# A change to a kernel

A Trainium2 kernel in raw Bass. Each change is traced through the code before it is run; then its result is given, and at the end why.

## The inputs

From the reference program:

~~~python
D_MODEL = 1024
BATCH = 1
SEQ = 512
DEPTH = 1
ATTN_HEADS = 8
HEAD_DIM = 64
ATTN_WIDTH = ATTN_HEADS * HEAD_DIM
MOBA_BLOCK = 256
MOBA_TOPK = 3
MOBA_QCHUNK = 128
REL_BUCKETS = 32
REL_MAX_DISTANCE = 2048
GMLP_WIDTH = D_MODEL // 2
GMLP_GROUPS = 8
GMLP_GROUP_DIM = GMLP_WIDTH // GMLP_GROUPS
GMLP_CHUNK = 128
PEER_HEADS = 8
PEER_NKEYS = 128
PEER_EXPERTS = PEER_NKEYS * PEER_NKEYS
PEER_QDIM = 128
PEER_HALF = PEER_QDIM // 2
PEER_TOPK = 16
PEER_TOKCHUNK = 128
IN_WIDTH = 3 * ATTN_WIDTH + 2 * GMLP_WIDTH + 2 * D_MODEL
NORM_EPS = 1e-6
NEG_INF = -1e30
kernel_name = "hybrid_moba_gmlp_peer_block"
_drawn_inputs = setup_inputs
def setup_inputs(seed: int = 0) -> dict:
    key = jax.random.key(seed)
    ks = jax.random.split(key, 24)
    f32 = jnp.float32
    L = DEPTH
    def nrm(k, shape, scale):
        return jax.random.normal(k, shape, f32) * scale
    return {
        "x": nrm(ks[0], (BATCH, SEQ, D_MODEL), 1.0),
        "c": nrm(ks[1], (BATCH, D_MODEL), 1.0),
        "ada_w": nrm(ks[2], (L, D_MODEL, 6 * D_MODEL), 0.5 * D_MODEL ** -0.5),
        "ada_b": nrm(ks[3], (L, 6 * D_MODEL), 0.02),
        "pre_g1": 1.0 + nrm(ks[4], (L, D_MODEL), 0.02),
        "post_g1": 1.0 + nrm(ks[5], (L, D_MODEL), 0.02),
        "w_in": nrm(ks[6], (L, D_MODEL, IN_WIDTH), D_MODEL ** -0.5),
        "gmlp_ln_g": 1.0 + nrm(ks[7], (L, GMLP_WIDTH), 0.02),
        "gmlp_ln_b": nrm(ks[8], (L, GMLP_WIDTH), 0.02),
        "gmlp_w_s": nrm(ks[9], (L, GMLP_GROUPS, GMLP_CHUNK, GMLP_CHUNK), GMLP_CHUNK ** -0.5),
        "gmlp_b_s": 1.0 + nrm(ks[10], (L, GMLP_GROUPS, GMLP_CHUNK), 0.02),
        "rel_bias": nrm(ks[11], (REL_BUCKETS, ATTN_HEADS), 0.5),
        "w_branch_attn": nrm(ks[12], (L, ATTN_WIDTH, D_MODEL), ATTN_WIDTH ** -0.5),
        "w_branch_gmlp": nrm(ks[13], (L, GMLP_WIDTH, D_MODEL), GMLP_WIDTH ** -0.5),
        "w_out": nrm(ks[14], (L, D_MODEL, D_MODEL), D_MODEL ** -0.5),
        "pre_g2": 1.0 + nrm(ks[15], (L, D_MODEL), 0.02),
        "post_g2": 1.0 + nrm(ks[16], (L, D_MODEL), 0.02),
        "peer_w_query": nrm(ks[17], (L, D_MODEL, PEER_HEADS * PEER_QDIM), D_MODEL ** -0.5),
        "peer_sub_keys": nrm(ks[18], (L, 2, PEER_NKEYS, PEER_HALF), PEER_HALF ** -0.5),
        "peer_u": nrm(ks[19], (L, PEER_EXPERTS, D_MODEL), D_MODEL ** -0.5),
        "peer_v": nrm(ks[20], (L, PEER_EXPERTS, D_MODEL), D_MODEL ** -0.5),
    }
def setup_inputs(seed=0):
    import zlib
    import numpy as np
    out = dict(_drawn_inputs(seed))
    spreads = {}
    factors = {'gmlp_ln_g': 3.466, 'gmlp_ln_b': 3.648, 'gmlp_b_s': 2.87, 'post_g2': 8.0}
    for name, (base, spread) in spreads.items():
        noise = np.random.default_rng([zlib.crc32(name.encode()), seed]).standard_normal(out[name].shape)
        drawn = base * np.exp(spread * noise) if base else spread * noise
        out[name] = jnp.asarray(drawn.astype(out[name].dtype))
    for name, factor in factors.items():
        out[name] = (out[name] * factor).astype(out[name].dtype)
    return out
~~~

## The kernel

This version passes the check below. Parts that the changes do not touch are left out, as marked.

~~~python
from contextlib import ExitStack
import math
import numpy as np
import concourse.bass as bass
from concourse import mybir
P = 128
D = 1024
S = 512
NT = S // P
KD = D // P
HALF = 512
H, DH = 8, 64
# ... lines 13 to 57 left out
DT = NT - 1
EX = P // 2
DS = DT * P - EX
# ... lines 61 to 64 left out
BEGUN = 2
# ... lines 66 to 71 left out
def begun_early(n, c):
    return isinstance(n, int) and n == 0 and c < BEGUN
def split(n, c):
    return computed(n, c) - BEGUN
# ... lines 76 to 152 left out
def build(nc, x, c, ada_w, ada_b, rows_g, w_in, ln_gb, w_s, b_s, rel, w_branch, w_out, w_query, keys,
  u_exp, u_by_key, v_exp, hot, ident_in, anti_in, out):
    bias_dram = nc.dram_tensor("bias_scratch", [H, 2 * S], F32, kind="Internal").ap()
    ctx = ExitStack()
    with ctx:
        def sb(name, shape, dt=F32):
            return ctx.enter_context(nc.sbuf_tensor(name, shape, dt))
        def sem(name):
            return ctx.enter_context(nc.semaphore(name))
# ... lines 162 to 236 left out
        h2_hi = at("h2_hi", split_at, [P, KD, DS], F32R)
        h2_lo = at("h2_lo", split_at + 10, [P, KD, DS], F32R)
        picksT = at("picksT", 178.5, [P, 3, DS])
# ... lines 240 to 254 left out
        w_row = at("w_row", 131.5, [P, STEP, DS])
# ... lines 256 to 259 left out
        gel = at("gel", 169.5, [P, 2, DS])
        gated = at("gated", 172.5, [P, 2, DS])
        g_both = at("g_both", 177, [P, 2, DS, 2], F32R)
# ... lines 263 to 266 left out
        a_out = [at(f"a_out{s}", 28 + 1.25 * s, [P, DS]) for s in range(3)]
        a_early = at("a_early", 32.5, [P, DS])
        h2T_kept = at("h2T_kept", 0, [P, KD, DS])
        gel_begun = [at(f"gel_begun{c}", 12 + 1.25 * c, [P, DS]) for c in range(BEGUN)]
# ... lines 271 to 279 left out
        def y_bank(t, f):
            return (banks[2 * t + f] if t < DT - 1 else banks[6 + f])[:, :]
# ... lines 282 to 302 left out
        banks = [ctx.enter_context(nc.psum_tensor(f"bank{i}", [P, HALF], F32)) for i in range(8)]
        bank_full = [sem(f"bank_full{i}") for i in range(8)]
        bank_free = [sem(f"bank_free{i}") for i in range(8)]
        def bank(*job):
            return banks[PLACES[job][0]]
# ... lines 308 to 344 left out
        w_full, w_staged, picks_copied = sem("w_full"), sem("w_staged"), sem("picks_copied")
# ... lines 346 to 352 left out
        u_hi_done, u_lo_done, v_hi_done, v_lo_done, a_full, gel_done, gated_done, g_hi_done, g_lo_done, v_done = (
            sem(n) for n in ("u_hi_done", "u_lo_done", "v_hi_done", "v_lo_done", "a_full", "gel_done",
# ... lines 355 to 370 left out
        ALL_GROUPS = DS // 4
# ... lines 372 to 382 left out
        a_dram = nc.dram_tensor("a_scratch", [N_RUN, P, DS], F32, kind="Internal").ap()
# ... lines 384 to 409 left out
        def _(sp):
# ... lines 411 to 481 left out
            def load_gates(q, b):
                sp.dma_start(w_row[:, q, 0:DS - EX].rearrange("p (t n) -> p t n", t=SPLIT), w_rows[b]).then_inc(w_row_in[q], 16)
# ... lines 484 to 499 left out
            sp.dma_start(h2T_kept, h2T[:, :, 0:DS]).then_inc(x_saved, 16)
# ... lines 501 to 549 left out
        def _(pool):
# ... lines 551 to 637 left out
            pool.wait_ge(a_full, BEGUN)
            gather_v(0, 0)
            pool.wait_ge(gated_done, BEGUN)
# ... lines 641 to 662 left out
        def _(pe):
# ... lines 664 to 866 left out
            def spread(g, place, ones, gates):
# ... lines 868 to 872 left out
                for j in range(4):
                    last = pe.matmul(banks[6 + place % 2][:, j * P:(j + 1) * P], ones[:, j], gates[:, j],
                                     start=True, stop=True)
                last.then_inc(w_full, 1)
            def first_ahead(k, part):
                o = banks[4 + k % 2][:, 0:DS]
# ... lines 879 to 882 left out
                for d in (2 * part, 2 * part + 1):
                    last = pe.matmul(o, u_early[k % 4][:, d], h2T[:, d, 0:DS], start=(d == 0), stop=(d == KD - 1))
# ... lines 885 to 902 left out
            def first_begun(c, part):
                o = banks[4 + c][:, 0:DS]
# ... lines 905 to 910 left out
                if part == 3:
                    last.then_inc(a_full, 1)
# ... lines 913 to 927 left out
            def first(n, c):
# ... lines 929 to 932 left out
                if not isinstance(j, int) or j >= 2:
                    pe.wait_ge(gel_done, j - 1)
                o = banks[6 + r][:, 0:DS]
# ... lines 936 to 939 left out
                last.then_inc(a_full, 1)
            def second(n, c):
# ... lines 942 to 945 left out
                both = g_both[:, r, DS - EX:DS].rearrange("p t a -> p (t a)")
                for f in range(2):
                    o, half = banks[2 * (DT - 1) + f][:, :], slice(f * HALF, (f + 1) * HALF)
# ... lines 949 to 952 left out
                for t in range(DT - 1):
                    hi, lo = (g_both[:, r, t * P:(t + 1) * P, a] for a in range(2))
                    for f in range(2):
                        o, half = banks[2 * t + f][:, :], slice(f * HALF, (f + 1) * HALF)
# ... lines 957 to 965 left out
            first(0, BEGUN)
            for c in range(RUN):
                if c >= BEGUN:
# ... lines 969 to 979 left out
            pe.wait_ge(gel_done, NK)
            pe.wait_ge(v_rows_used[1], N_STEP)
            for f in range(2):
                half = slice(f * HALF, (f + 1) * HALF)
                pe.matmul(banks[6 + f][EX:P, :], fold[:, 1], acc_x[:, half], start=True, stop=True)
                pe.wait_ge(parts_copied, f + 1)
                pe.matmul(banks[6 + f][0:EX, :], fold[:, 0], y_parts[:, half], start=True, stop=True).then_inc(folded, 1)
        @block.scalar
        def _(act):
# ... lines 989 to 1020 left out
            def out_of_banks(b):
                for j in range(4):
# ... lines 1023 to 1028 left out
                    else:
                        act.activation((zu, zv)[b - 3][:, j, :], o[:, :], ACT.Gelu_apprx_tanh).then_inc(done, 1)
# ... lines 1031 to 1157 left out
            def picks_across(t):
                o = take(act, "kT", t)
                n = min(P, DS - t * P)
# ... lines 1161 to 1179 left out
            h2_across(2)
            x_squares(3)
            query(2, 0)
            def stage(g, r, t, at_token):
                act.wait_ge(w_full, g + 1)
                o = banks[6 + r][:, :].rearrange("p (t b) -> p b t", t=4)
                tokens = slice(at_token, at_token + 4) if isinstance(at_token, int) else bass.ds(at_token, 4)
                act.activation(staged[t][:, :, tokens], o, ACT.Copy).then_inc(w_staged, 1)
            def late_hots(m, t):
                n = m + (EARLY - EARLY // 4 + t * DS_GROUPS // 4 + 1)
                for j in range(4):
                    ins = act.activation(late_apart[:, j], lane, ACT.Abs,
                                         bias=picksT[:, 0, bass.ds(m * 16 + (t * P + 12 + j), 1)], scale=-1.0)
                ins.then_inc(apart_done, 1)
                act.wait_ge(apart_done, n)
                act.activation(hot1[3], late_apart, ACT.Relu, bias=one, scale=-1.0).then_inc(hot1_act, 1)
            def stages(t, lo, hi):
                with act.Fori(lo, hi) as m:
                    for r in range(4):
                        stage(m * 4 + (t * DS_GROUPS + r), r % 2, t, m * 16 + 4 * r)
                        if r == 0:
                            late_hots(m, t)
            def first_hots(g):
                r = g % 2
                if g >= 2:
                    act.wait_ge(w_full, g - 1)
                if g >= 1:
                    act.wait_ge(hot1_act, g)
                for j in range(4):
                    at_t = slice(4 * g + j, 4 * g + j + 1)
                    ins = act.activation(apart[:, j], lane, ACT.Abs, bias=picksT[:, 0, at_t], scale=-1.0)
                ins.then_inc(apart_done, 1)
                act.wait_ge(apart_done, g + 1)
                act.activation(first_hot1[r], apart, ACT.Relu, bias=one, scale=-1.0).then_inc(hot1_act, 1)
            act.wait_ge(h2_ready, NT)
            act.wait_ge(sq_ready, sq[0])
            multiplied(act, *group("y"))
            act.wait_ge(pool_const, 2)
            stored(act, ("kT", 0))
            first_hots(0)
            first_hots(1)
            query(2, 1)
            h2_across(3)
            for g in range(EARLY):
                stage(g, g % 2, 0, 4 * g)
                if g in AHEAD_OUT:
                    k = AHEAD_OUT[g]
                    act.wait_ge(a_early_full, k + 1)
                    if k >= 3:
                        act.wait_ge(a_saved, 16 * (k - 2))
                    act.activation(a_out[k % 3], banks[4 + k % 2][:, 0:DS], ACT.Copy).then_inc(a_copied, 1)
                if g + 2 < EARLY:
                    first_hots(g + 2)
                step, t, n = WITH_GROUP[g] if g < len(WITH_GROUP) else (None, 0, 0)
                if step == "query" and n in (3, 7):
                    query(t, n // 4)
                elif step == "match":
                    match_keys(t)
                if g == 14:
                    gates_exp(1)
                if g == 26:
                    gates_exp(2)
            act.wait_ge(h2x_in, 32)
            act.activation(h2_hi, h2T[:, :, 0:DS], ACT.Copy).then_inc(h2_hi_done, 1)
            gates_exp(3)
            picks_across(1)
            picks_across(2)
            act.wait_ge(a_saved, 16 * N_RUN)
            stages(0, EARLY // 4, DS_GROUPS // 4)
            act.wait_ge(h2_lo_done, 1)
            act.wait_ge(x_saved, 16 * (NT + 1))
            act.wait_ge(ex_in, 64)
            multiplied(act, ("kT", 1), *group("pq"))
            stages(1, 0, DS_GROUPS // 4)
            act.wait_ge(w_stored[0], 16)
            def u_high(n, c):
                if is_ahead(c):
                    return
                j, q, r = n * RUN + c, c % STEP, c % 2
                act.wait_ge(u_raw_in[q], 16 * u_turn(n, c))
# ... lines 1260 to 1268 stand in the diff
                act.wait_ge(v_raw_in[q], 16 * turn(n, c))
                if not isinstance(j, int) or j >= 2:
                    act.wait_ge(v_done, j - 1)
                act.activation(v_hi[:, r], v_raw[:, q], ACT.Copy).then_inc(v_hi_done, 1)
            def half_gates(n, c):
                j, q = n * RUN + c, c % STEP
                at_j = slice(j, j + 1) if isinstance(j, int) else bass.ds(j, 1)
                act.activation(w_row[:, q, DS - EX:DS], staged[SPLIT][:, at_j].rearrange("p o t -> p (o t)"), ACT.Copy)
            def block_step(n, c):
                b, r = n * RUN + c, c % 2
                if not begun_early(n, c):
                    if is_ahead(c):
                        act.wait_ge(a_early_in, n * 16 + 16)
                    else:
                        act.wait_ge(a_full, computed(n, c + 1))
                    if not isinstance(b, int) or b >= 2:
                        act.wait_ge(gated_done, b - 1)
                    act.activation(gel[:, r], a_early if is_ahead(c) else banks[6 + r][:, 0:DS], ACT.Gelu_apprx_tanh)\
                        .then_inc(gel_done, 1)
                if not isinstance(b, int) or 0 < b and b + 2 < NK:
                    u_high(n, c + 2)
                act.wait_ge(gated_done, b + 1)
                if not isinstance(b, int) or b >= 2:
                    act.wait_ge(v_done, b - 1)
                act.activation(g_both[:, r, :, 0], gated[:, r], ACT.Copy).then_inc(g_hi_done, 1)
                if not isinstance(b, int) or b + 1 < NK:
                    half_gates(n, c + 1)
                    v_high(n, c + 1)
# ... lines 1297 to 1308 stand in the diff
                    if c % STEP == 1:
                        own_gelu(n * (RUN // STEP) + c // STEP)
            run(0)
            with act.Fori(1, N_RUN - 1) as n:
                run(n)
            run(N_RUN - 1)
            act.wait_ge(v_rows_used[1], N_STEP)
            act.wait_ge(sq_ready, sq[0])
            act.activation(junk3, acc0, ACT.Square, accum_out=y_sq[:, 2 * DT:2 * DT + 1]).then_inc(y_squared, 1)
            act.wait_ge(y_full, 1)
            for f in range(2):
                act.activation(y_parts[:, f * HALF:(f + 1) * HALF], banks[2 * (DT - 1) + f][:, :], ACT.Copy)\
                    .then_inc(parts_copied, 1)
            for t in range(DT):
                if t < DT - 1:
                    act.wait_ge(y_full, t + 2)
                for f in range(2):
                    if t == DT - 1:
                        act.wait_ge(folded, f + 1)
                    act.wait_ge(y_squared, 2 * t + f + 1)
                    act.activation(junk3[:, 0:HALF], y_bank(t, f), ACT.Square,
                                   accum_out=y_sq[:, 2 * t + f:2 * t + f + 1]).then_inc(y_squared, 1)
        @block.vector
        def _(dve):
            chain = [0]
            def link(ins):
                chain[0] += 1
                ins.then_inc(dve_chain, 1)
                dve.wait_ge(dve_chain, chain[0])
            dve.wait_ge(cond_exp, 1)
            link(dve.tensor_scalar(scol, ecol, 1.0, None, ALU.add))
            link(dve.reciprocal(scol, scol))
            link(dve.tensor_tensor(scol, scol, ccol, ALU.mult))
            dve.memset(ones, 1.0).then_inc(cond_ready, 1)
            o = take(dve, "colT")
            dve.tensor_copy(ada_b_col[:, 0:KD], o[:, 0:KD])
            dve.tensor_scalar(ada_b_col[:, KD:2 * KD], o[:, KD:2 * KD], 1.0, None, ALU.add)
            dve.tensor_copy(gain1_col, o[:, 2 * KD:3 * KD]).then_inc(free("colT"), 1)
            stored(dve, ("colT",))
            def plus_bias(b):
                o = take(dve, "ada", b)
                half = mod(b // 2)[:, (b % 2) * HALF:(b % 2 + 1) * HALF]
                dve.tensor_tensor(half, o[:, :], half, ALU.add).then_inc(free("ada", b), 1)
            def with_gain(row):
                n, one, by = {2: (0, 0.0, ALU.add), 4: (1, 1.0, ALU.add), 5: (2, math.sqrt(D), ALU.mult)}[row]
                stored(dve, ("ada", 2 * row), ("ada", 2 * row + 1))
                dve.wait_ge(gains_in, 16)
                dve.scalar_tensor_tensor(mod(row), mod(row), one, gains[:, n], by, ALU.mult).then_inc(mods_ready, 1)
            def chunks(b):
                n = ADA_ORDER.index(b)
                s = sums[:, n % 2]
                if n >= 2:
                    a = ADA_ORDER[n - 2]
                    multiplied(dve, ("col", a) if a < ADA_COLS else ("ada", a))
                w = ada_landed(dve, b, 0)
                ins = dve.tensor_scalar(s, w[:, 0, :], scol[:, 0:1], None, ALU.mult)
                for k in range(1, KD):
                    link(ins)
                    if k == 4:
                        ada_landed(dve, b, 1)
                    ins = dve.scalar_tensor_tensor(s, w[:, k, :], scol[:, k:k + 1], s, ALU.mult, ALU.add)
                ins.then_inc(chunks_summed, 1)
            def column(b):
                o = take(dve, "col", b)
                at_b = slice(4 * (b % 2), 4 * (b % 2) + 4)
                if b < 2:
                    link(dve.tensor_tensor(shift_col[:, at_b], o[:, 0:4], ada_b_col[:, 0:KD][:, at_b], ALU.add))
                else:
                    link(dve.tensor_tensor(scale_col[:, at_b], o[:, 0:4], ada_b_col[:, KD:2 * KD][:, at_b], ALU.add))
                    link(dve.tensor_tensor(scale_col[:, at_b], scale_col[:, at_b], gain1_col[:, at_b], ALU.mult))
                dve.nop().then_inc(free("col", b), 1)
            def rows_scaled(q):
                for k in (2 * q, 2 * q + 1):
                    ins = dve.tensor_scalar(xnT[:, k], xnT[:, k], scale_col[:, k:k + 1], shift_col[:, k:k + 1],
                                            ALU.mult, ALU.add)
                ins.then_inc(h_scaled, 1)
            def rows_low(q):
                dve.wait_ge(h_hi_done, q + 1)
                dve.wait_ge(h_scaled, q + 1)
                two = slice(2 * q, 2 * q + 2)
# ... lines 1389 to 1644 left out
                settled()
            def divide(t):
                dve.wait_ge(expd_ready, t + 1)
                heads = expd[t].rearrange("p (h k) -> p h k", h=PH)
                tick(dve.tensor_reduce(esum, heads, AX, ALU.add))
                settled()
                tick(dve.reciprocal(einv, esum))
                settled()
                dve.tensor_tensor(picks[t][:, 2, :].rearrange("p (h k) -> p h k", h=PH), heads,
                                  einv.unsqueeze(2).to_broadcast([P, PH, TOPK]), ALU.mult).then_inc(picks_ready, 1)
            x_step(0)
            h2_step(0)
            x_step(1)
            h2_step(1)
            multiplied(dve, *group("mT"))
            dve.wait_ge(h2_ready, 2)
            pick(0)
            x_step(2)
            divide(0)
            multiplied(dve, *[("h2T", t, f) for t in range(2) for f in range(2)])
            pick(1)
            pick(2)
            divide(1)
            pick(3)
            divide(2)
            tick(dve.scalar_tensor_tensor(starts.bitcast(U32), picks[SPLIT][:, 0, :], float(NK), picks[SPLIT][:, 1, :],
                                          ALU.mult, ALU.add))
            settled()
            dve.nop().then_inc(ex_ready, 1)
            dve.wait_ge(h2_hi_done, 1)
            dve.tensor_tensor(h2_lo, h2T[:, :, 0:DS], h2_hi.bitcast(F32), ALU.subtract).then_inc(h2_lo_done, 1)
            by_four = [picks[OWN][:, a].rearrange("p (n s) -> p n s", s=GRP) for a in range(3)]
            mine = (slice(0, 3, 2), slice(0, 2)), (slice(4, 6), slice(2, 4))
            for to, of in mine:
                ins = dve.scalar_tensor_tensor(idx_by[:, :, to], by_four[0][:, :, of], float(NK), by_four[1][:, :, of],
                                               ALU.mult, ALU.add)
            tick(ins)
            settled()
            dve.wait_ge(ex_in, 64)
            by_two = [ex_picks[:, a].rearrange("p (n s) -> p n s", s=XGRP) for a in range(2)]
            dve.tensor_copy(idx_by[:, :, 1:4:2], by_two[0].bitcast(U32)).then_inc(idx_ready, 1)
            stored(dve, ("kT", 1), ("kT", 2))
            dve.wait_ge(pool_const, 2)
            def u_low(n, c):
                if is_ahead(c):
                    return
                q, r = c % STEP, c % 2
                dve.wait_ge(u_hi_done, split(n, c + 1))
                dve.tensor_tensor(u_lo[:, r], u_raw[:, q], u_hi[:, r].bitcast(F32), ALU.subtract)\
                    .then_inc(u_lo_done, 1)
            def four_groups(m):
                for r in range(4):
                    dve.wait_ge(w_full, m * 4 + (r - 3))
                    if r < 3:
                        dve.tensor_tensor(hot1[r], lane.unsqueeze(1).to_broadcast([P, 4, P]),
                                          picksT[:, 0, bass.ds(m * 16 + 4 * r, 4)].unsqueeze(2).to_broadcast([P, 4, P]),
                                          ALU.is_equal)
                    for j in range(4 - POOL_ROWS[r]):
                        token = bass.ds(m * 16 + (4 * r + j), 1)
                        ins = dve.tensor_scalar(hot2[r][:, j], lane, picksT[:, 1, token], picksT[:, 2, token],
                                                ALU.is_equal, ALU.mult)
                    ins.then_inc(hots_dve, 1)
            with dve.Fori(EARLY // 4, ALL_GROUPS // 4 - 1) as m:
                four_groups(m)
            u_low(0, BEGUN)
            with dve.Fori(ALL_GROUPS // 4 - 1, ALL_GROUPS // 4) as m:
                four_groups(m)
            divide(3)
            dve.wait_ge(a_saved, 16 * N_RUN)
            dve.wait_ge(hot1_act, EARLY + (ALL_GROUPS - EARLY) // 4)
            link(dve.memset(acc0, 0.0))
            dve.wait_ge(picks_ready, NT)
            for to, of in mine:
                ins = dve.tensor_copy(gate_by[:, :, to], by_four[2][:, :, of])
            ins.then_inc(ex_placed, 1)
            dve.tensor_copy(gate_by[:, :, 1:4:2], by_two[1]).then_inc(ex_placed, 1)
            def v_low(n, c):
                j, q, r = n * RUN + c, c % STEP, c % 2
                dve.wait_ge(v_hi_done, j + 1)
                dve.tensor_tensor(v_lo[:, r], v_raw[:, q], v_hi[:, r].bitcast(F32), ALU.subtract)\
# ... lines 1725 to 1731 stand in the diff
                if not isinstance(b, int) or 0 < b and b + 2 < NK:
                    u_low(n, c + 2)
                dve.wait_ge(g_hi_done, b + 1)
                dve.tensor_tensor(g_both[:, r, :, 1], gated[:, r], g_both[:, r, :, 0].bitcast(F32), ALU.subtract)\
                    .then_inc(g_lo_done, 1)
            def next_values(n, c):
                b = n * RUN + c
                if not isinstance(b, int) or b + 1 < NK:
                    v_low(n, c + 1)
            def own(n, q):
                part = q % 2
                slots = range(part * PART, (part + 1) * PART)
                rows_in = 16 * PART
                if q < 2:
                    dve.wait_ge(u_rows_in[part], n * rows_in + rows_in)
                    for s in slots:
                        ins = dve.scalar_tensor_tensor(u_rows[s], u_rows[s], 1.0, h2x if s in EXTRA else h2_own,
                                                       ALU.mult, ALU.mult, accum_out=dots[:, s:s + 1])
                    ins.then_inc(u_rows_used[part], 1)
                    return
                after_first = not isinstance(n, int) or n > 0
                if q == 2:
                    dve.wait_ge(own_gelu_done, n + 1)
                    if after_first:
                        dve.wait_ge(v_rows_used[1], n)
                    at_n = slice(n, n + 1) if isinstance(n, int) else bass.ds(n, 1)
                    dve.tensor_tensor(coef, dots_gelu, gate_by[:, at_n].rearrange("p o s -> p (o s)"), ALU.mult)\
                        .then_inc(coef_tick, 1)
                    dve.wait_ge(coef_tick, n + 1)
                dve.wait_ge(v_rows_in[part], n * rows_in + rows_in)
                for s in slots:
                    into = acc_x if s in EXTRA else acc0
                    if s == 1 and after_first:
                        dve.wait_ge(acc_tick, n * 4 - 1)
                    elif s == 1:
                        dve.wait_ge(ex_placed, 3)
                    elif s == 2:
                        dve.wait_ge(acc_tick, n * 4 + 1)
                    elif s == 3:
                        dve.wait_ge(acc_tick, n * 4 + 2)
                    elif s == 4:
                        dve.wait_ge(v_rows_used[0], n + 1)
                    elif s == 5:
                        dve.wait_ge(acc_tick, n * 4 + 4)
                    ins = dve.scalar_tensor_tensor(into, v_rows[s], coef[:, s:s + 1], into, ALU.mult, ALU.add)
                    ins.then_inc(v_rows_used[part] if s % PART == PART - 1 else acc_tick, 1)
            v_low(0, 0)
            dve.wait_ge(h2x_in, 32)
            dve.wait_ge(ex_placed, 2)
            dve.wait_ge(w_full, ALL_GROUPS)
            dve.memset(acc_x, 0.0).then_inc(ex_placed, 1)
            def blocks(n, some):
                for c in some:
                    block_step(n, c)
                    own(n * (RUN // STEP) + c // STEP, c % STEP)
                    next_values(n, c)
            blocks(0, range(STEP))
            two = ident.rearrange("p (t a) -> p t a", a=2)
            dve.tensor_tensor(fold[:, 0], two[:, :, 0], two[:, :, 1], ALU.add)
            dve.tensor_tensor(fold[:, 1], ident[:, 0:EX], ident[:, EX:P], ALU.add).then_inc(fold_ready, 1)
            blocks(0, range(STEP, RUN))
            with dve.Fori(1, N_RUN - 1) as n:
                blocks(n, range(RUN))
            blocks(N_RUN - 1, range(RUN))
            dve.wait_ge(v_rows_used[1], N_STEP)
            dve.wait_ge(y_normed, 1)
            dve.wait_ge(x_returned, 16 * NT)
            r = y_rstd[:, DT:DT + 1]
            link(dve.scalar_tensor_tensor(acc0, acc0, r, gate2, ALU.mult, ALU.mult))
            dve.tensor_tensor(acc0, x_back[:, OWN, :], acc0, ALU.add).then_inc(out_ready, 1)
            for t in range(DT):
                r = y_rstd[:, t:t + 1]
                dve.wait_ge(y_normed, t + 2)
                for f in range(2):
                    half = slice(f * HALF, (f + 1) * HALF)
                    link(dve.scalar_tensor_tensor(y_out[:, t, half], y_bank(t, f), r, gate2[:, half],
                                                  ALU.mult, ALU.mult))
                    dve.tensor_tensor(y_out[:, t, half], x_back[:, t, half], y_out[:, t, half], ALU.add)\
                        .then_inc(out_ready, 1)
def kernel(x, c, ada_w, ada_b, pre_g1, post_g1, w_in, gmlp_ln_g, gmlp_ln_b, gmlp_w_s, gmlp_b_s, rel_bias,
# ... lines 1812 to 1837 left out
~~~

## The check

Each version is built for the chip and then run in the instruction-level simulator with its race detector on. The run must end, and the outputs must be finite and agree with the reference within bounds. A version can fail by a data race, a semaphore race, a deadlock, NaN or inf, wrong values, a read of memory that it has not written, or a refusal by the build. The simulator fills memory that was never written with NaN and refuses most reads of bytes that still belong to an earlier tile.

## Change 1, to the kernel above

~~~diff
--- before.py
+++ after.py
@@ -1260,9 +1260,14 @@
                 if not isinstance(j, int) or j > BEGUN:
                     act.wait_ge(a_full, computed(n, c - 1))
                 act.activation(u_hi[:, r], u_raw[:, q], ACT.Copy).then_inc(u_hi_done, 1)
-            stages(2, 0, 3)
+            def gelu_begun(c):
+                act.wait_ge(a_full, c + 1)
+                act.activation(gel_begun[c], banks[4 + c][:, 0:DS], ACT.Gelu_apprx_tanh).then_inc(gel_done, 1)
+            stages(2, 0, 2)
             act.wait_ge(w_upper_stored, 16)
             u_high(0, BEGUN)
+            stages(2, 2, 3)
+            gelu_begun(0)
             stages(2, 3, (ALL_GROUPS - 2 * DS_GROUPS) // 4)
             def v_high(n, c):
                 j, q, r = n * RUN + c, c % STEP, c % 2
@@ -1297,12 +1302,11 @@
             def own_gelu(n):
                 act.wait_ge(u_rows_used[1], n + 1)
                 act.activation(dots_gelu, dots, ACT.Gelu_apprx_tanh).then_inc(own_gelu_done, 1)
-            for c in range(BEGUN):
-                act.wait_ge(a_full, c + 1)
-                act.activation(gel_begun[c], banks[4 + c][:, 0:DS], ACT.Gelu_apprx_tanh).then_inc(gel_done, 1)
+            v_high(0, 0)
             act.wait_ge(w_staged, ALL_GROUPS)
             half_gates(0, 0)
-            v_high(0, 0)
+            for c in range(1, BEGUN):
+                gelu_begun(c)
             def run(n):
                 for c in range(RUN):
                     block_step(n, c)
@@ -1725,7 +1729,7 @@
                     .then_inc(v_lo_done, 1)
             def block_step(n, c):
                 b, q, r = n * RUN + c, c % STEP, c % 2
-                dve.wait_ge(gel_done, b + 1)
+                dve.wait_ge(gel_done, BEGUN if begun_early(n, c) else b + 1)
                 dve.wait_ge(w_row_in[q], 16 * turn(n, c))
                 dve.tensor_tensor(gated[:, r], gel_begun[c] if begun_early(n, c) else gel[:, r], w_row[:, q], ALU.mult)\
                     .then_inc(gated_done, 1)
~~~

### Trace

1. Hunks, in order.
 - ACT, before the block loop: `gelu_begun(c)` becomes a function that waits on `a_full`, reads `banks[4 + c]`, writes `gel_begun[c]` and raises `gel_done`. `stages(2, 0, 3)` is cut at 2, with `u_high(0, BEGUN)` after the cut. `gelu_begun(0)` goes before the last `stages`.
 - ACT, later: the old gelu loop goes. The order becomes `v_high(0, 0)`, the `w_staged` wait, `half_gates(0, 0)`, `gelu_begun(1)`.
 - DVE `block_step`: the `gel_done` threshold becomes 2 for blocks 0 and 1.

2. Sizes. DS = 3·128 − 64 = 320, so ALL_GROUPS = 80. With 32 groups per full token tile, `stages(2, 0, 2)` handles groups 64..71, `stages(2, 2, 3)` handles 72..75, and the last call handles 76..79. Stage r reads `banks[6 + r % 2]`: group 78 reads bank 6 and group 79 reads bank 7.

3. Does DVE see the half gates of block 0? `half_gates(0, 0)` writes `w_row[:, 0, DS - EX:DS]` and has no increment. Formerly `v_high(0, 0)` followed it, and DVE's `v_low(0, 0)` waited for `v_hi_done` 1. That cover is gone, but `gelu_begun(1)` now follows on ACT's strict FIFO and `dve.wait_ge(gel_done, BEGUN)` needs 2. For block 1, `half_gates(0, 1)` precedes `v_high(0, 1)`, which DVE awaits in `v_low(0, 1)`. Covered for both blocks.

4. Does the new threshold deadlock? ACT reaches `gelu_begun(1)` without needing `gated_done`; its `v_high(0, 0)` waits on `v_raw_in[0]`, not on the rows that Pool gathers after `a_full` 2. Both `a_full` counts come from `first_begun` on PE. The printed lines form no cycle. The placement of `first_begun` among the spreads is left out, so the wait for `a_full` 1 before group 76 is not fully checkable.

5. Can PE overwrite banks 4 or 5 too soon? `second(0, 0)` targets `banks[2 * (DT - 1) + f]`, banks 4 and 5. Its gate operands `g_both` come from ACT's `block_step(0, 0)`, behind `gelu_begun(1)`. Both gelus have read their banks by then.

6. `u_high(0, BEGUN)` keeps its `w_upper_stored` and `u_raw_in` waits; j = 2 skips the `a_full` wait. DVE's `u_low(0, BEGUN)` waits on `u_hi_done` as before. The addresses of `u_hi` and `v_hi` are left out. `gel_begun[0]` covers 12 to 13.25 KiB, above `h2T_kept`, which ends at 10 KiB; other tenants there are not printed.

7. Who else consumes `gel_done`? PE's `first(n, c)` has `if not isinstance(j, int) or j >= 2: pe.wait_ge(gel_done, j - 1)`. The call `first(0, BEGUN)` gives j = 2, waits for 1, and writes `o = banks[6 + r][:, 0:DS]`; with two alternating banks and j even, that is bank 6.

8. What did `gel_done` 1 mean before? The first gelu stood behind `stages(2, 3, 4)` on ACT, so its completion also meant that group 78's read of bank 6 was over. Now `gelu_begun(0)` stands after group 75, and `gel_done` 1 says nothing about groups 76..79.

9. Does something else hold `first(0, 2)` back? Its U operands depend on `u_high(0, 2)`, now after group 71, and on DVE's `u_low(0, 2)`, issued before `four_groups(19)`. Neither follows group 78's stage. A two-bank spread needs only group 77 staged before it fills bank 7 for group 79. After `spread(79)`, PE can therefore start `first(0, 2)` in bank 6 while ACT's `stage(78)` still reads it. The Trainium skill's PSUM page states that TensorE writing and ScalarE reading one bank and quadrant together is a collision. The lines just before `first(0, BEGUN)` and the head of `first` are left out; no printed line waits for `w_staged` there.

10. Is block 3 exposed too? It waits for `gel_done` 2, raised by `gelu_begun(1)` after `act.wait_ge(w_staged, ALL_GROUPS)`, so bank 7 is free. Blocks from j = 4 on wait for 3 or more, as before. The final total of `gel_done` is unchanged, so `pe.wait_ge(gel_done, NK)` still holds.

11. Weighing: the DVE side was repaired for the new order, while PE's threshold of 1 for j = 2 lost its cover of group 78 in bank 6. The forecast is an unordered TensorE write against a ScalarE read of bank 6. The remaining doubt is a `w_staged` wait in the omitted PE lines.

Verdict before the run: it fails with a data race (chance of passing: 36 in 100).

### Result

The version passed the check. It also gave the right result on a Trainium2 chip.

## Why change 1 passed

A near version failed with a data race:

~~~text
RaceCondition: Single-core race (core 0)
READ(w_row_147) without proper synchronization with prior op WRITE(w_row_147) which is Activation instruction #546, but this READ is only synchronized with Activation instructions through #545.
Prior Instruction I-7153 : ACT Activation wait:S[w_staged]>=80 out=[dt.float32@w_row_147_set+256:[[1280, 128], [1, 64]]] in=[dt.float32@staged2_144_set:[[8192, 128], [1, 64]], 0, 1, 0] func=ActivationFunctionType.Copy 
[cut]
~~~

From that version to this one:

~~~diff
--- before.py
+++ after.py
@@ -1730,5 +1730,5 @@
             def block_step(n, c):
                 b, q, r = n * RUN + c, c % STEP, c % 2
-                dve.wait_ge(gel_done, b + 1)
+                dve.wait_ge(gel_done, BEGUN if begun_early(n, c) else b + 1)
                 dve.wait_ge(w_row_in[q], 16 * turn(n, c))
                 dve.tensor_tensor(gated[:, r], gel_begun[c] if begun_early(n, c) else gel[:, r], w_row[:, q], ALU.mult)\
~~~

The easiest place to break is block 0's half of `w_row`. `half_gates(0, 0)` writes `w_row[:, q, DS - EX:DS]` with no increment. Of its successors on ACT, DVE needs something raised later. `v_high(0, 0)` used to follow it and now precedes it, so `v_low(0, 0)`, which waits for `v_hi_done` 1, no longer covers the write. `gelu_begun(0)` also precedes it.

The line that holds is `dve.wait_ge(gel_done, BEGUN if begun_early(n, c) else b + 1)`. It needs 2, and the second increment comes from `gelu_begun(1)`, issued after `half_gates(0, 0)` on ACT, whose queue the skill pages call strict FIFO.

The near version waited for `b + 1`, which is 1 at block 0. Its message names a `w_row` write at +256, which equals DS − EX = 320 − 64, under `w_staged` >= 80. That is `half_gates(0, 0)`, instruction #546. The read is synchronized only through #545, likely `v_high(0, 0)`. The threshold is the only difference between the versions.

For bank 6, no printed line orders `first(0, BEGUN)` after group 78's read. The passing run implies an ordering, but its line cannot be named from the print. The right result on a chip agrees, though one chip run proves no ordering.

The trace in hindsight. Step 9 went wrong. It concluded "PE can therefore start `first(0, 2)` in bank 6 while ACT's `stage(78)` still reads it", although it had found only that one cover was lost. Step 8 is sound: `gel_done` 1 no longer implies that group 78 was read. Step 9 also checked the U operands and the spread's bank reuse, and it noted that the lines before `first(0, BEGUN)` and the head of `first` are left out. It still stated the overlap as possible, which the printed code does not establish, and step 11 made it the forecast.

The printed code did show a deliberate repair of the DVE wait for exactly the moved write, and step 3 traced that correctly. That was the hazard the near version's run exposed, and it deserved the weight in the last step. The second candidate, bank 6, is not a fault in the passing version according to its run. The counts of 80 groups, offset 256 and j = 2 stand on recount.

To carry over. When a write without its own increment is moved relative to its neighbours on a strict FIFO engine, check that some increment on a later compute instruction or drain of that engine (not on a bare nop) is one the reader really waits for, at the value that only that increment can reach. A lost cover is a race only once every other ordering path is ruled out.
